# A change to a kernel

A Trainium2 kernel in raw Bass. Each change is traced through the code before it is run; then its result is given, and at the end why.

## The inputs

From the reference program:

~~~python
D_MODEL = 1024
BATCH = 1
SEQ = 256
DEPTH = 2
N_META = 16
N_A_LAYERS = DEPTH // 2
N_B_LAYERS = DEPTH - N_A_LAYERS
POOL_WINDOWS = (2, 4, 8, 16)
POOL_GROUP = D_MODEL // len(POOL_WINDOWS)
SB_HEADS = 16
SB_HEAD_DIM = D_MODEL // SB_HEADS
Q_BLOCK = 128
PEER_HEADS = 8
PEER_N_KEYS = 128
PEER_N_EXPERTS = PEER_N_KEYS * PEER_N_KEYS
PEER_TOPK = 16
PEER_QUERY_DIM = 256
PEER_HALF = PEER_QUERY_DIM // 2
PEER_CHUNK = 16
EPS = 1e-6
DEPTH_2 = 1
MEM_LEN = 256
MOBA_HEADS = 8
MOBA_HEAD_DIM = 64
MOBA_BLOCK = 256
MOBA_TOPK = 3
MOBA_Q_CHUNK = 32
RET_HEADS = 4
RET_QK_DIM = 128
RET_V_DIM = 128
RET_CHUNK = 128
ROPE_BASE = 10000.0
MEM_HEADS = 4
MEM_HEAD_DIM = 128
REL_BUCKETS = 32
REL_MAX_DIST = 2048
D_FF = 2816
CONV_WIDTH = 3
NEG_INF = -1e30
MOBA_W = MOBA_HEADS * MOBA_HEAD_DIM
RET_QK_W = RET_HEADS * RET_QK_DIM
RET_V_W = RET_HEADS * RET_V_DIM
MEM_W = MEM_HEADS * MEM_HEAD_DIM
IN_SPLIT_AT = tuple(int(s) for s in np.cumsum(IN_SIZES)[:-1])
D_IN = int(sum(IN_SIZES))
def setup_inputs(seed=0):
    out = dict(first_inputs(seed))
    for name, value in second_inputs(seed + 1).items():
        if name != "x":
            out[name + "_2"] = value
    return out
def setup_inputs(seed=0):
    import zlib
    import numpy as np
    out = dict(_drawn_inputs(seed))
    spreads = {}
    factors = {'kv_norm': 2.816,
     'k_norm': 5.648,
     'q_norm': 5.212,
     'g_mix_2': 4.879,
     'ret_gn_gain_2': 8.0,
     'g_mem_2': 8.0,
     'g_ffn_2': 14.77,
     'conv_b_2': 15.024,
     'g_final_2': 8.096,
     'rel_bias_2': 3.389}
    for name, (base, spread) in spreads.items():
        noise = np.random.default_rng([zlib.crc32(name.encode()), seed]).standard_normal(out[name].shape)
        drawn = base * np.exp(spread * noise) if base else spread * noise
        out[name] = jnp.asarray(drawn.astype(out[name].dtype))
    for name, factor in factors.items():
        out[name] = (out[name] * factor).astype(out[name].dtype)
    return out
~~~

## The kernel

This version passes the check below. Parts that the changes do not touch are left out, as marked.

~~~python
from contextlib import ExitStack
import numpy as np
import concourse.bass as bass
from concourse import mybir
D = 1024
SEQ = 256
META = 16
LTOK = SEQ + META
DC = D // 128
EPS = 1e-6
NEG = -1e30
EXPERTS = 128 * 128
PEER_H = 8
TOPK = 16
DFF = 2816
# ... lines 16 to 23 stand in the diff
GB = 32
SLOTS = PEER_H * TOPK
TILES = [(0, 128), (128, 128), (256, META)]
UNITS = [("pool", 2), ("wq", 16), ("keys", 2),
         ("kA", 8), ("vA", 8), ("qA", 8), ("oA", 8), ("wqA", 16), ("keysA", 2),
         ("kB", 8), ("vB", 8), ("qB", 8), ("oB", 8), ("wqB", 16), ("keysB", 2),
         ("in_T", 20), ("in_v", 12), ("mem_k", 4), ("mem_v", 4), ("in_z", 24),
         ("br", 12), ("out", 8), ("up", 44), ("down", 22)]
N_UNITS = sum(n for _, n in UNITS)
N_RING = N_UNITS - 6
FRONT = ["vA", "kA", "qA", "oA", "wqA", "vB", "kB", "qB", "oB", "wqB"]
PARTS = {"qa": ("in_T", 0, 4), "ka": ("in_T", 4, 4), "qr": ("in_T", 8, 4), "kr": ("in_T", 12, 4), "qm": ("in_T", 16, 4),
         "va": ("in_v", 0, 4), "vr": ("in_v", 4, 4), "gr": ("in_v", 8, 4)}
ORDER = ["pool", "wq"] + FRONT + ["mem_k", "mem_v", "vr", "gr", "va", "qr", "kr", "qa", "ka", "qm",
                                          "in_z", "br", "out", "up", "down"]
SIDE = dict(mem=3, memT=6, mem_k=9, mem_v=22, trev=36, n2=42, n2T=46, x=49, flip=56)
AHEAD = 6
AHEAD_AT = (62, 70, 78, 86, 94, 102)
PLAN_PE = [dict(kv=5, v=10, k=19, q=31, qe=36, kt=38, qt=41, stick=43, o=68, oe=72, f1=76, wq=77, wqe=82, qr=83, sc=85,
                wq2=85, wqe2=90, qr2=91, sc2=93),
           dict(kv=5, v=9, k=13, q=18, qe=22, kt=24, qt=27, stick=29, o=67, oe=71, f1=75, wq=76, wqe=81, qr=82, sc=84,
                wq2=84, wqe2=89, qr2=90, sc2=92)]
PLAN_DVE = [dict(kv=4, xT=8, kd=33, kn=35, qd=38, qn=40, stick=44, o=69, f1=74, topk=87, topk2=107, end=126),
            dict(kv=4, xT=7, kd=18, kn=20, qd=24, qn=26, stick=30, o=68, f1=73, topk=86, topk2=106, end=126)]
PLAN_ACT = [dict(kv=4, v=20, k=32, ks=34, kt=40, q=38, qs=39, qt=42, stick=44, o=69, f1=74, wq=80, wqe=83, sc=86, wq2=88,
                 wqe2=91, sc2=94, topk=87, topk2=107, end=126),
            dict(kv=4, v=13, k=18, ks=19, kt=26, q=24, qs=25, qt=28, stick=30, o=68, f1=73, wq=79, wqe=82, sc=85, wq2=87,
                 wqe2=90, sc2=93, topk=86, topk2=106, end=126)]
ACT_FROM = 86
PICKS = [(0, 0, 0, 1), (0, 0, 1, 1), (0, 0, 2, 2), (0, 0, 4, 2), (0, 0, 6, 2), (0, 2, 0, 1), (0, 1, 0, 4), (0, 1, 4, 4),
         (1, 0, 0, 4), (1, 0, 4, 4), (1, 1, 0, 4), (1, 1, 4, 4)]
PICK_AT = {(0, 1): (4, 12), (0, 2): (17, 27), (0, 4): (33, 45), (0, 6): (49, 59), (2, 0): (58, 66), (1, 0): (66, 92), (1, 4): (92, 118)}
HEAD_AT = {2: 0, 3: 7, 4: 15, 5: 23, 6: 31, 7: 39}
WARM = 34
def pick_steps(H):
    return 5 * 2 * H * 4 + 6 + 5 * H * 3 + 8 + 6 * 4 * H
def gate_share(H):
    return (5 * 2 * H * 4 + 6 + 5 * H * 3) / pick_steps(H)
LAG = 2
Y_AT = 3
META_ROWS_AT = 56
YR_AT = 4
V_BEHIND = 2
PAIRS = [(0, 1, 16, 0), (1, 3, 8, 16), (4, 4, 4, 40), (8, 8, 1, 56)]
COL = {}
_at = 0
for _name, _n in [("mix0", 8), ("mix1", 8), ("kvn", 8), ("gmix", 8), ("gmem", 8), ("gffn", 8),
                  ("knorm", 1), ("qnorm", 1), ("convb", 44), ("convw", 132)]:
    COL[_name] = _at
    _at += _n
NCOL = _at
CST = {}
_at = 0
for _name, _n in [("ident", 128), ("tri", 128), ("ones", 128), ("iota", 16), ("sel", 16), ("valid", 384)]:
    CST[_name] = _at
    _at += _n
NCST = _at
CS2 = {}
_at = 0
for _name, _n in [("swap", 128), ("flip", 128), ("cosq", 256), ("sinq", 256), ("cosk", 256), ("sink", 256),
                  ("decay", 4 * 384), ("bucket", 384), ("future", 384)]:
    CS2[_name] = _at
    _at += _n
NCS2 = _at
def program(nc, xin, metain, units, cols, cst, cs2, poolm, bc_rows, peer_u, peer_v, mem, rel, out):
    fp32 = mybir.dt.float32
    bf16 = mybir.dt.bfloat16
    u32 = mybir.dt.uint32
    fp32r = mybir.dt.float32r
    ALU = mybir.AluOpType
    ACT = mybir.ActivationFunctionType
    AX = mybir.AxisListType.X
    ds = bass.ds
    ctx = ExitStack()
    with ctx:
        def sb(name, shape, dt=fp32):
            return ctx.enter_context(nc.sbuf_tensor(name, shape, dt))
        sems = {}
        def S(name):
            if name not in sems:
                sems[name] = ctx.enter_context(nc.semaphore(name))
            return sems[name]
# ... lines 106 to 123 left out
        A1W = (NU + NV) * 1024
# ... lines 125 to 131 left out
        a1 = sb("a1", [128, A1W])
        ug = a1[:, 0:NU * 1024].rearrange("p (n d) -> p n d", d=1024)
        vg = a1[:, NU * 1024:A1W].rearrange("p (n d) -> p n d", d=1024)
# ... lines 135 to 255 left out
        early_at = {U0["pool"] + m: vg[:, m, :] for m in range(2)}
        early_at.update({U0["wq"] + m: vg[:, 2 + m, :] for m in range(4)})
# ... lines 258 to 376 left out
        def _(g):
# ... lines 378 to 381 left out
            def row_u(t, k, n):
                if n >= NU:
                    g.wait_ge(S("dot"), n + 1 - NU)
                g.indirect_dma_start(ug[:, n % NU, :], None, peer_u,
                                     bass.IndirectOffsetOnAxis(ap=eidx[:, t, k:k + 1], axis=0))\
                    .then_inc(S(f"u{n % NU}"), 16)
            def row_v(t, k, n):
                if n >= NV and on_dve(n - NV):
                    g.wait_ge(S("vdve"), dve_slots[n + 1 - NV])
                elif n >= NV:
                    g.wait_ge(S("vsum"), pe_slots[n + 1 - NV])
                elif n < 6:
                    g.wait_ge(S("w_used"), U0["wq"] + max(0, n - 1))
                g.indirect_dma_start(vg[:, n % NV, :], None, peer_v,
                                     bass.IndirectOffsetOnAxis(ap=eidx[:, t, k:k + 1], axis=0))\
                    .then_inc(S(f"v{n % NV}"), 16)
# ... lines 398 to 408 left out
        def _(pe):
# ... lines 410 to 440 left out
                    w = unit()
                    for n, t in enumerate(tiles):
                        c0, P = TILES[t]
                        for j in range(2):
                            last = nc.tensor.matmul(ps[0:P, b0 + 2 * n + j, :], lhs(c, c0, P),
                                                    w[:, j * 512:(j + 1) * 512], start=c == 0, stop=c == chunks - 1)
                    used(last)
                    if between:
                        between(c + 1)
                for n, t in enumerate(tiles):
                    owe(reader, first + n + 1, b0 + 2 * n, b0 + 2 * n + 1)
            def cols_out(J, N, reader, banks, first=0, between=None, c0=0, x=xT):
                for j in range(J):
                    w = unit()
                    b = banks[j % len(banks)]
                    claim(b)
                    for c in range(DC):
                        last = nc.tensor.matmul(ps[:, b, 0:N], w[:, c * 128:(c + 1) * 128], x[:, c, c0:c0 + N],
                                                start=c == 0, stop=c == DC - 1)
                    used(last)
                    owe(reader, first + j + 1, b)
                    if between:
                        between(j + 1)
            def x_at(c, c0, P):
                return xT[:, c, c0:c0 + P]
            pe.wait_ge(S("zeroed"), 1)
            for _ in range(WARM):
                nc.tensor.matmul(ps[:, 7, :], zb[:, 0:128], zb[:, :], start=True, stop=True)
            pe.wait_ge(S("zeroed"), 4)
            pe.wait_ge(S("ld_p"), 16)
            pe.wait_ge(S("x_ready"), AT["n0"][2] + 3)
            for c in range(DC):
                e = slice(c * 128, (c + 1) * 128)
                P_ = poolP[:, c // 2, :, :]
                nc.tensor.matmul(ps[:, c, 0:LTOK], hn[:, 0, e], P_[:, 0, :], start=True, stop=False)
                nc.tensor.matmul(ps[:, c, 128:256], hn[:, 1, e], P_[:, 1, 128:256], start=False, stop=False)
                meta_at = ((c // 2) * 3 + 2) * LTOK
                meta_cols = a1[0:META, meta_at:meta_at + 512].rearrange("p (a b) -> p a b", b=256)[:, :, 0:META]
                nc.tensor.matmul(ps[:, c, :].rearrange("p (a b) -> p a b", b=256)[:, :, 0:META], hn[0:META, 2, e],
                                 meta_cols, start=False, stop=True).then_inc(S("pool_pe"), 1)
                owe("pool_ev", c + 1, c)
            pe.wait_ge(S("pool_ev"), DC)
            pe.wait_ge(S("pw"), 2)
            mix_w = [unit(), unit()]
            def mix(t, halves=(0, 1)):
                c0, P = TILES[t]
                for u in halves:
                    claim(2 * t + u)
                    for g in range(2):
                        for c in range(2):
                            last = nc.tensor.matmul(ps[0:P, 2 * t + u, g * 256:(g + 1) * 256],
                                                    xT[:, 4 * u + 2 * g + c, c0:c0 + P],
                                                    mix_w[u][:, (2 * g + c) * 256:(2 * g + c + 1) * 256],
                                                    start=c == 0, stop=c == 1)
                    if t == 2:
                        used(last)
                if t < 2:
                    last.then_inc(S("mix_pe"), 1)
                if halves[-1] == 1:
                    owe("mix0_h", t + 1, 2 * t, 2 * t + 1)
            def sums_begin(P, b=6):
                claim(b, b + 1)
                for j in range(2):
                    nc.tensor.matmul(ps[0:P, b + j, :], zb[:, 0:P], zb[:, :], start=True, stop=False)
            def keep_warm(n, b):
                claim(b)
                for _ in range(n):
                    nc.tensor.matmul(ps[:, b, :], zb[:, 0:128], zb[:, :], start=True, stop=True)
            def turn_half(tag, t, tb, a, ready, done):
                claim(tb + a)
                pe.wait_ge(S("x_ready"), ready)
                for c in range(4):
                    last = nc.tensor.transpose(ps[:, tb + a, c * 128:(c + 1) * 128],
                                               hn[:, t, (4 * a + c) * 128:(4 * a + c + 1) * 128], ident)
                last.then_inc(S("turned"), 1)
                owe("turned_out", AT[tag][3] + done, tb + a)
            def sums_slot(P, k, n, vfill, b=6):
                if on_dve(n):
                    return
                if on_act(n):
                    pe.wait_ge(S("diag_a"), act_slots[n + 1])
                else:
                    pe.wait_ge(S("diag"), pe_slots[n + 1] - act_slots[n + 1])
                pe.wait_ge(S(f"v{k % NV}"), vfill)
                for j in range(2):
                    last = nc.tensor.matmul(ps[0:P, b + j, :], diag[:, pe_slots[n] % ND, 0:P],
                                            vg[:, k % NV, j * 512:(j + 1) * 512], start=False,
                                            stop=n == 16 + 4 * SLOTS - 1)
                last.then_inc(S("vsum"), 1)
            def sums_end(t, m, b=6):
                P = TILES[t][1]
                if m in (3, 4):
                    pe.wait_ge(S("vdve"), dve_slots[16 + (m - 1) * SLOTS])
                for j in range(2):
                    e = slice(j * 512, (j + 1) * 512)
                    last = nc.tensor.matmul(ps[0:P, b + j, :], ident[0:P, 0:P],
                                            acc[:, e] if m in (3, 4) else h[0:P, t, e], start=False, stop=True)
                last.then_inc(S("y_pe"), 1)
                owe("y", m, b, b + 1)
            def beside(base):
                return Beside(lambda k: sums_slot(128, k, base + k, 16 * ((base + k) // NV + 1)), LAG)
            def q_unit(w, j, a, b):
                for c in range(DC):
                    last = nc.tensor.matmul(ps[:, j % 2, a:b], w[:, c * 128:(c + 1) * 128], xT[:, c, a:b],
                                            start=c == 0, stop=c == DC - 1)
                return last
            def head_scores(hd, tiles):
                for t in tiles:
                    c0, P = TILES[t]
                    b, o = ((2, 0), (2, 256), (3, 0))[t]
                    if t != 1:
                        claim(b)
                    for j in (2 * hd, 2 * hd + 1):
                        last = nc.tensor.matmul(ps[0:P, b, o:o + 128], qT0[:, j % 4, c0:c0 + P],
                                                keys0[:, j * 128:(j + 1) * 128], start=True, stop=True)
                        o += 128
                last.then_inc(S("sc0_pe"), 1)
                if 1 in tiles:
                    owe("scB", hd + 1, 2)
                    owe("scM", hd + 1, 3)
            def head_unit(j):
                w = unit()
                claim(j % 2)
                used(q_unit(w, j, 0, LTOK))
                owe("q0_ev", j // 2 + 2, j % 2)
            def f0_turned(tag, t):
                transposes(tag, lambda t: hn[0:TILES[t][1], t, :], [t])
            mix(0)
            mix(1)
            mix(2, (0,))
            for a in range(2):
                turn_half("f0A", 0, 6, a, AT["f0A"][2] + 1, 2)
            mix(2, (1,))
            pe.wait_ge(S("turned_out"), AT["f0A"][3] + 2)
            w2 = [unit(), unit()]
            claim(0, 1)
            for j in range(2):
                last = q_unit(w2[j], j, 0, 128)
            last.then_inc(S("q00_pe"), 1)
            pe.wait_ge(S("q0_ev"), 1)
            pe.wait_ge(S("ld_k"), 32)
            head_scores(0, [0])
            f0_turned("f0B", 1)
            f0_turned("f0M", 2)
            pe.wait_ge(S("turned_out"), AT["f0M"][3] + 1)
            for j in range(2):
                used(q_unit(w2[j], j, 128, LTOK))
                owe("q0_ev", 2, j)
            pe.wait_ge(S("q0_ev"), 2)
            pe.wait_ge(S("scA"), 1)
            head_scores(0, [1, 2])
            head_unit(2)
            head_unit(3)
            pe.wait_ge(S("q0_ev"), 3)
            head_scores(1, [0, 1, 2])
            (_, a_base), (_, m_base), (_, b_base) = gathers(0)
            sums_begin(128)
            first = beside(a_base)
            for hd, a in HEAD_AT.items():
                first.to(a)
                head_unit(2 * hd)
                first.to(a + 4)
                head_unit(2 * hd + 1)
                first.to(a + 7)
                pe.wait_ge(S("q0_ev"), hd + 2)
                head_scores(hd, [0, 1, 2])
            first.to(META_ROWS_AT)
            claim(0, 1)
            pe.wait_ge(S("m_rep"), 1)
            for j in range(2):
# ... lines 611 to 616 left out
            for k in range(16):
                sums_slot(META, k, m_base + k, 16 * ((m_base + k) // NV + 1), META_BANK)
# ... lines 619 to 1520 left out
        def _(dve):
# ... lines 1522 to 1684 left out
            def dot(t, k, n):
                dve.wait_ge(S(f"u{n % NU}"), 16 * (n // NU + 1))
# ... lines 1687 to 1690 left out
                v.scalar_tensor_tensor(ug[:, n % NU, :], ug[:, n % NU, :], 1.0, ps2(0) if t == 2 else ps2(4),
                                       ALU.mult, ALU.mult, accum_out=dots[:, k % 8:k % 8 + 1]).then_inc(S("dot"), 1)
            def coef(t, k, n, gate):
# ... lines 1694 to 1697 left out
                if on_dve(n):
                    d, c = dve_slots[n], slice(k % 8, k % 8 + 1)
                    link(v.tensor_tensor(cgt[:, c], gel[:, c], gate, ALU.mult))
                    dve.wait_ge(S(f"v{n % NV}"), 16 * (n // NV + 1))
# ... lines 1702 to 1709 left out
                    v.scalar_tensor_tensor(acc[:, :], vg[:, n % NV, :], cgt[:, c], old, ALU.mult, ALU.add)\
# ... lines 1711 to 2245 left out
~~~

## The check

Each version is built for the chip and then run in the instruction-level simulator with its race detector on. The run must end, and the outputs must be finite and agree with the reference within bounds. A version can fail by a data race, a semaphore race, a deadlock, NaN or inf, wrong values, a read of memory that it has not written, or a refusal by the build. The simulator fills memory that was never written with NaN and refuses most reads of bytes that still belong to an earlier tile.

## Change 1, to the kernel above

~~~diff
--- before.py
+++ after.py
@@ -16,8 +16,8 @@
 FFC = DFF // 128
 RET_DK = 128
 R = 6
-NU = 6
-NV = 8
+NU = 8
+NV = 6
 ND = 6
 TURNS = 9
 PE_TURN = 0.4
~~~

### Trace

1. Inventory. There is one hunk: `NU` goes from 6 to 8 and `NV` from 8 to 6. It touches `A1W`, the views `ug` and `vg` of `a1`, `early_at`, the semaphores `u0..u7` and `v0..v5`, the gathers `row_u` and `row_v`, and the readers `dot`, `coef` and `sums_slot`.

2. Space and bounds. `A1W = (NU + NV) * 1024` is 14336 before and after, so `a1` does not grow. `ug` is now columns 0..8191 and `vg` 8192..14335. The number of `u` and `v` semaphores together stays 14.

3. Do the early weights still fit? `early_at` places pool units in `vg[:, 0..1]` and four `wq` units in `vg[:, 2 + m]`, slots 2..5. Six slots exist, so the highest index is legal. In `row_v`, n = 0..5 takes the branch `elif n < 6`. For n=2 the wait is `U0["wq"] + 1`, the first `wq` unit used; for n=5 it is `U0["wq"] + 4`. Every early slot is guarded. n=6 goes to `n >= NV`.

4. Pool matrices in `a1`. The largest `meta_at` is (3*3+2)*272 = 2992, plus 512 gives 3504, inside `ug` both ways. The boundary is not crossed.

5. The `ug` ring. `row_u` writes slot `n % NU`, increments `u{n % NU}`, and waits `dot >= n + 1 - NU`. For n=8 that is `dot >= 1`, after row 0. `dot` waits `16 * (n // NU + 1)` on the same name: n=0 gives 16, n=8 gives 32, n=527 gives u7 at 16*66 = 1056. Writer and reader both index by n, so eight slots work.

6. The `vg` ring on the vector engine. `coef` reads `vg[:, n % NV, :]` and waits on `v{n % NV}` for `16 * (n // NV + 1)`. That also goes by n and agrees with `row_v`.

7. The `vg` ring on the tensor engine. `sums_slot(P, k, n, vfill)` waits `S(f"v{k % NV}")` and reads `vg[:, k % NV, ...]`, with k local to a block, while `vfill` is `16 * ((base + k) // NV + 1)`. Does k % NV equal n % NV? Only when the base is a multiple of `NV`. `SLOTS` is 8*16 = 128, a meta block has 16 rows, and the constant `16 + 4 * SLOTS` is the total. The body of `gathers` is left out; its unpacking order and these sizes indicate bases 0, 128 and 144, then 272 and 400. All are multiples of 8. Modulo 6 they are 0, 2, 0, 2 and 4.

8. First block, base 0: k=0 uses slot 0 at 16; k=127 uses slot 1 at 16*22 = 352, and the gather for 127 is v1's 22nd fill. Correct.

9. Meta block, base 128, k=0: the gather for n=128 goes to slot 2 (128 % 6) and raises v2. The tensor engine waits v0 >= 16*(128//6+1) = 352. Fills of v0 are n=0, 6, ..., 126, twenty-two of them, so row 126 meets the wait and slot 0 is read, which holds row 126 instead of 128. The coefficient in `diag` belongs to 128, so the product is wrong as well.

10. Is that read ordered with the next write of slot 0? Row 132 goes there. Its gate in `row_v` is `vsum >= pe_slots[127]` (or the vector counterpart), which covers only consumption of row 126. The matmul for n=128 comes later on the tensor queue, and its `vsum` increment is not awaited by that gather. The DMA write and the matmul read of slot 0 are unordered. For k=2, slot 2 is read at n=130, while row 134 writes slot 2 gated only on row 128. The same hole. The Trainium skill's DMA page says ordering with a transfer comes from semaphore waits; none joins these two.

11. Does it hang before that? At k=4, n=132 waits v4 >= 368, the 23rd fill, row 136. That gather is gated on row 130, already consumed. At k=11, n=143-4=139 waits for row 143, gated on 137. The meta block therefore advances, with no cycle. In the block at 272, n=396 (k=124) would wait for row 400 of the next block, a possible later hang, but it comes after the meta rows.

12. Semaphore question: v0 may rise to 368 before or after the wait for 352. The threshold is already met by row 126, so the wait's meaning does not hang on that increment; the memory conflict is the clearer fault.

13. Weighing. `ug`, the early weights and the space total all hold. The local index k in `sums_slot` no longer names the slot the gather filled once the base is 128. The first fault met is the unordered gather write against the tensor engine's read of the wrong `vg` slot; wrong sums would follow, and a later hang is possible. The forecast is a data race.

Verdict before the run: it fails with a data race (chance of passing: 4 in 100).

### Result

The version failed with a data race.

~~~text
RaceCondition: Single-core race (core 0)
READ(a1) without proper synchronization with prior op WRITE(a1) that updates v0 to 368, but this READ only waited on v0 >= 352. The prior op is SDMA packets on SWDGE queue 0 (qPoolDynamic) engines 0,1,2,3,4,5,6,7,8,9,10,11,12,13,14,15 (#267 on engine 0).
Prior Instruction I-1662 :  PL DMACopy out=[dt.float32@a1_set+8192:[[14336, 128], [1, 1024]]] in=[dt.float32@in_peer_v_set:[[1024, 32768], [1, 1024]], dt.uint32@eidx_set+260:[[384, 128], [1, 1]], R[Pool_last_index_1660]] queue=qPoolDynamic mode=Copy oob_is_err=True cce_op=AluOpType.bypass single_packet=False ant_dge_precooked=False  update:S[v0]+=16
Current Instruction I-5735 :  PE Matmult wait:S[v0]>=352 out=[dt.float32@ps_set+1024:[[4096, 16], [1, 512]]] in=[dt.float32@a1_set+8192:[[14336, 128], [1, 512]], dt.float32@diag_set+256:[[768, 128], [1, 16]]] start_tensor_calc=False stop_tensor_calc=False tile_size=(128, 32) tile_position=(0, 0) 
~~~

## Trying a fix

Steps 9 and 10 found it: the prior write's `eidx_set+260` is meta k=4, row 132, raising `v0` to 368; the current read at `a1_set+8192` waits 352. Both `k % NV` in `sums_slot` must be `n % NV`, as in `row_v`; this serves every base.

~~~diff
--- before.py
+++ after.py
@@ -522,8 +522,8 @@
                 else:
                     pe.wait_ge(S("diag"), pe_slots[n + 1] - act_slots[n + 1])
-                pe.wait_ge(S(f"v{k % NV}"), vfill)
+                pe.wait_ge(S(f"v{n % NV}"), vfill)
                 for j in range(2):
                     last = nc.tensor.matmul(ps[0:P, b + j, :], diag[:, pe_slots[n] % ND, 0:P],
-                                            vg[:, k % NV, j * 512:(j + 1) * 512], start=False,
+                                            vg[:, n % NV, j * 512:(j + 1) * 512], start=False,
                                             stop=n == 16 + 4 * SLOTS - 1)
                 last.then_inc(S("vsum"), 1)
~~~

Row 128 now waits `v2` for 352, its own 22nd fill, and reads slot 2; row 134 refills that slot only after row 128's sum. Space and counts stay as they are. The remaining risk is order: six value slots let the gathers run less far ahead, so an interleaving in left-out lines could deadlock, or a left-out line could rest on the old ring sizes. Passing is likelier than not. Chance of passing: 70 in 100.

The patched version passed the check.

The run confirms that the operand and its wait now follow the gather's slot; the patched version was not run on a chip. The patch cures the fault and keeps both new ring sizes, adding no order beyond the ring's own. The two edited lines were tested only together. The forecast's fear of a deadlock, a guess at left-out lines, did not come true under this check.

## Why change 1 failed

A ring slot whose own semaphore is what orders its reader after its writer is safe only if the indices of the writer, the wait and the reader agree modulo the ring's depth. The block-local `k` agrees with the running `n` only when the base is a multiple of `NV`; before the change the bases (likely all multiples of 8) protected these lines.

A chip would get wrong sums too, by the code alone: slot 0 never holds row 128, whose coefficient multiplies it. That is not run on a chip.

The trace in hindsight. The forecast of a data race was right. Steps 9 and 10 decided it and hold: one finds the wrong slot and the wait, the other the missing order. Step 7 inferred the bases from the left-out `gathers`; the message settles the meta base as 128, and the others remain inferred. The wrong product of step 9 and the possible hang of step 11 were not reached by the failing run. The patched version removes the grounds for both: with `n % NV`, row 396 waits on v0's 67th fill, which is row 396 itself.

To carry over. When the depth of a ring with a semaphore for each slot changes, check that the indices of writer, wait and reader still agree modulo that depth. A block-local index in the reader, beside a running index in the writer, works only while every block's base is a multiple of the depth.
